# A change to a kernel

A Trainium2 kernel in raw Bass. Each change is traced through the code before it is run; then its result is given, and at the end why.

## The inputs

From the reference program:

~~~python
D_MODEL = 1024
BATCH = 1
SEQ = 256
DEPTH = 2
GRID_W = 64
CTX_LEN = 256
MLA_HEADS = 8
QK_NOPE = 64
QK_ROPE = 32
V_HEAD = 64
Q_LORA = 384
KV_LORA = 256
CONV_CH = 256
CONV_WIDTH = 31
SC_CH = 256
SC_WIDTH = 3
N_BRANCH = 3
D_FF = int(math.ceil(8 * D_MODEL / 3 / 256)) * 256
N_MOD = 6
ROPE_THETA = 10000.0
EPS = 1e-6
Q_BLOCK = 128
Q_A_END = Q_LORA
KV_A_END = Q_A_END + KV_LORA + QK_ROPE
GLU_END = KV_A_END + 2 * CONV_CH
SC_END = GLU_END + 3 * SC_CH
GATE_END = SC_END + N_BRANCH * D_MODEL
IN_COLS = GATE_END
kernel_name = 'hybrid_mla_conformer_shortconv_dit'
_drawn_inputs = setup_inputs
def setup_inputs(seed: int = 0) -> dict:
    key = jax.random.key(seed)
    ks = iter(jax.random.split(key, 32))
    def nrm(shape, scale):
        return jax.random.normal(next(ks), shape, jnp.float32) * scale
    def gain(shape):
        return 1.0 + nrm(shape, 0.02)
    return {
        'x': nrm((BATCH, SEQ, D_MODEL), 1.0),
        'c': nrm((BATCH, D_MODEL), 1.0),
        'ctx': nrm((BATCH, CTX_LEN, D_MODEL), 1.0),
        'c_ctx': nrm((D_MODEL,), 1.0),
        'w_mod': nrm((DEPTH, D_MODEL, N_MOD * D_MODEL), 0.5 * D_MODEL ** -0.5),
        'b_mod': nrm((DEPTH, N_MOD * D_MODEL), 0.01),
        'ln1_g': gain((DEPTH, D_MODEL)),
        'w_in': nrm((DEPTH, D_MODEL, IN_COLS), D_MODEL ** -0.5),
        'q_a_norm_g': gain((DEPTH, Q_LORA)),
        'w_q_b': nrm((DEPTH, Q_LORA, MLA_HEADS * (QK_NOPE + QK_ROPE)), Q_LORA ** -0.5),
        'kv_a_norm_g': gain((DEPTH, KV_LORA)),
        'w_kv_b': nrm((DEPTH, KV_LORA, MLA_HEADS * (QK_NOPE + V_HEAD)), KV_LORA ** -0.5),
        'w_mla_o': nrm((DEPTH, MLA_HEADS * V_HEAD, D_MODEL), (MLA_HEADS * V_HEAD) ** -0.5),
        'conv_dw': nrm((DEPTH, CONV_WIDTH, CONV_CH), CONV_WIDTH ** -0.5),
        'conv_dw_b': nrm((DEPTH, CONV_CH), 0.01),
        'conv_ln_g': gain((DEPTH, CONV_CH)),
        'conv_ln_b': nrm((DEPTH, CONV_CH), 0.01),
        'w_conv_o': nrm((DEPTH, CONV_CH, D_MODEL), CONV_CH ** -0.5),
        'sc_dw': nrm((DEPTH, SC_WIDTH, SC_CH), SC_WIDTH ** -0.5),
        'w_sc_o': nrm((DEPTH, SC_CH, D_MODEL), SC_CH ** -0.5),
        'w_o': nrm((DEPTH, D_MODEL, D_MODEL), D_MODEL ** -0.5),
        'ln2_g': gain((DEPTH, D_MODEL)),
        'w_ff1': nrm((DEPTH, D_MODEL, D_FF), D_MODEL ** -0.5),
        'w_ff3': nrm((DEPTH, D_MODEL, D_FF), D_MODEL ** -0.5),
        'w_ff2': nrm((DEPTH, D_FF, D_MODEL), D_FF ** -0.5),
        'final_g': gain((D_MODEL,)),
    }
def setup_inputs(seed=0):
    import zlib
    import numpy as np
    out = dict(_drawn_inputs(seed))
    spreads = {}
    factors = {'ctx': 4.631,
     'b_mod': 3.288,
     'ln1_g': 5.147,
     'q_a_norm_g': 27.337,
     'w_q_b': 2.718,
     'kv_a_norm_g': 26.359,
     'conv_dw_b': 64.0,
     'conv_ln_g': 200.0,
     'conv_ln_b': 200.0,
     'ln2_g': 21.222,
     'final_g': 23.082}
    for name, (base, spread) in spreads.items():
        noise = np.random.default_rng([zlib.crc32(name.encode()), seed]).standard_normal(out[name].shape)
        drawn = base * np.exp(spread * noise) if base else spread * noise
        out[name] = __import__('jax').numpy.asarray(drawn.astype(out[name].dtype))
    for name, factor in factors.items():
        out[name] = (out[name] * factor).astype(out[name].dtype)
    return out
~~~

## The kernel

This version passes the check below. Parts that the changes do not touch are left out, as marked.

~~~python
import math
from contextlib import ExitStack, contextmanager
import concourse.bass as bass
from concourse import mybir
D = 1024
SEQ = 256
DEPTH = 2
HEADS, NOPE, ROPE, VH = 8, 64, 32, 64
QL, KVL = 384, 256
CH = 256
TAPS, SC_TAPS = 31, 3
FF = 2816
GRID_W = 64
EPS = 1e-6
P = 128
DT = D // P
T = 2 * SEQ
# ... lines 18 to 22 left out
SCALE = (NOPE + ROPE) ** -0.5
CW = P
SLOTS = 4
SLOT = DT * CW
NMOD = 6
MSLOTS = 4
TURN = 16
STEPS = 8
# ... lines 31 to 38 stand in the diff
LN1, LN2, QG, KVG, CB, LNG, LNB, CDW, SCW = 0, 8, 16, 19, 21, 23, 25, 27, 27 + 2 * TAPS
ROWS = SCW + 2 * SC_TAPS
N_VEC = 9 + 1
FING, CVEC = 0, 8
# ... lines 43 to 47 left out
FF_GROUPS = [8, 8, 6]
HEAD_KINDS = ["keys", "queries", "values"]
AHEAD = 3
# ... lines 51 to 65 left out
    def next(self):
        self.n += 1
        return self.now()
@contextmanager
def turns(eng, times, steps):
    before = [(t, t.n, k) for t, k in steps]
    with eng.Fori(0, times) as i:
        for t, _, k in before:
# ... lines 74 to 80 left out
        self.bank, self.done, self.before, self.drained = bank, done, before, drained
class Place:
    def __init__(self):
        self.chunk, self.tiles, self.operand, self.unit, self.duo, self.square, self.added, self.heads, self.gates, self.mod = (Tally() for _ in range(10))
        self.turn = self.layers = 0
        self.uses = [Tally() for _ in range(4)]
        self.ring = 0
        self.z = 0
        self.split_by_slot = False
    def tile(self):
        b = self.ring % 4
        self.ring += 1
        before = self.uses[b].now()
        return Tile(b, self.tiles.next(), before, self.uses[b].next())
    @contextmanager
    def loop(self, eng, times, chunks=0, tiles=0, operands=0, units=0, duos=0, squares=0, heads=0, gates=0, mods=0, extra=()):
        self.ring = 0
# ... lines 98 to 103 left out
        self.ring = 0
def build(nc, x, c, ctx_in, c_ctx, w_mod, b_mod, ln1_g, w_in, q_a_norm_g, w_q_b, kv_a_norm_g,
# ... lines 106 to 110 left out
    with stack:
        def sb(name, shape, dt=F32):
            return stack.enter_context(nc.sbuf_tensor(name, shape, dt))
        def sem(name):
            return stack.enter_context(nc.semaphore(name))
        X = sb("X", [P, DT, T])
        Wraw = sb("Wraw", [P, SLOTS, SLOT])
        Whi = sb("Whi", [P, SLOTS, SLOT], F32R)
        Wlo = sb("Wlo", [P, SLOTS, SLOT], F32R)
        Hhi = sb("Hhi", [P, DT, T], F32R)
        Hlo = sb("Hlo", [P, DT, T], F32R)
# ... lines 122 to 137 left out
        V = sb("V", [P, 4, HEADS * VH])
        SQ, TG = V[:, 0:2, :], V[:, 2:4, :]
        SUM = sb("SUM", [P, T])
        ROOT = sb("ROOT", [P, T])
        RT = sb("RT", [P, 4])
        RSTD = sb("RSTD", [P, T])
        Z = sb("Z", [P, 2, T])
        TAB = sb("TAB", [P, T])
        IDN = sb("IDN", [P, P])
        ONES = sb("ONES", [P, P])
        ROWSEL = sb("ROWSEL", [P, 64])
        PAR = sb("PAR", [P, 4, P])
        MOD = sb("MOD", [P, DEPTH, NMOD * DT, 2])
        AV = sb("AV", [P, DT, 2])
# ... lines 152 to 180 left out
        banks = [stack.enter_context(nc.psum_tensor(f"bank{b}", [P, T], F32)) for b in range(4)]
        S = [stack.enter_context(nc.psum_tensor(f"scores{b}", [P, T], F32)) for b in range(2)]
# ... lines 183 to 206 left out
        mod_done = sem("mod_done")
        tile_done = sem("tile_done")
        drained = [sem(f"drained{b}") for b in range(4)]
        sq_done = sem("sq_done")
        sq_summed = sem("sq_summed")
        root_done = sem("root_done")
        z_done = sem("z_done")
        op_hi = sem("op_hi")
        op_lo = sem("op_lo")
# ... lines 216 to 241 left out
        def parts(kind, slot):
# ... lines 243 to 254 left out
            dst = [w[:, slot, 0:groups * packed_w].rearrange("p (g n) -> p g n", g=groups) for w in (Whi, Wlo)]
# ... lines 256 to 261 left out
        def split_hi(act, at, kind):
# ... lines 263 to 270 left out
            if at.tiles.n:
                act.wait_ge(tile_done, at.tiles.now())
# ... lines 273 to 276 left out
        def split_lo(eng, mine, at, kind):
            slot = at.chunk.n % SLOTS
            if slot % 2 == mine if at.split_by_slot else mine:
                eng.wait_ge(hi_done, at.chunk.now() + 1)
# ... lines 281 to 283 left out
            at.chunk.next()
        NS = [2, 1]
        half = [slice(s * SEQ, (s + 1) * SEQ) for s in range(2)]
        def by_stream(ap, l):
            return ap.rearrange("p (s n) -> p s n", s=2)[:, 0:NS[l], :]
# ... lines 289 to 295 stand in the diff
            for row, v in ((CVEC, c[0]), (CVEC + DT, c_ctx), (FING, final_g)):
                sp.dma_start(PST[row:row + DT, 0, 3 * P:4 * P],
                             v.rearrange("(t p) -> t p", p=P)).then_inc(shared_in, 16)
            def load(w, row0, k, col, width):
                slot, n = at.chunk.n % SLOTS, at.chunk.n
                if at.chunk.var is not None:
                    sp.wait_ge(lo_done[slot], at.chunk.var * (at.chunk.step // SLOTS) + n // SLOTS)
# ... lines 303 to 309 left out
            def mod(l, v, k, stage):
# ... lines 311 to 354 left out
            for l in range(DEPTH):
# ... lines 356 to 435 left out
                for g, n in enumerate(FF_GROUPS):
# ... lines 437 to 448 left out
                    def down(i):
                        for j in range(4):
                            load(w_ff2[l], g0 * P, n, i * (4 * CW) + j * CW, CW)
                            loaded()
# ... lines 453 to 466 left out
        def _(pool):
# ... lines 468 to 474 left out
            pool.memset(ONES[:, :], 1.0).then_inc(consts, 1)
# ... lines 476 to 481 left out
            def clear_sum(roots):
                if roots:
                    pool.wait_ge(root_done, roots)
                v = mark(pool.memset(SUM[:, :], 0.0))
                pool.wait_ge(pool_step, v)
            def add_square(n):
                slot = at.square.n % 2
                if at.added.n:
                    pool.wait_ge(sq_summed, at.added.n)
                pool.wait_ge(sq_done, at.square.n + 1)
# ... lines 492 to 497 stand in the diff
            at.split_by_slot = True
            for _ in range(AHEAD):
                look()
            look("rope")
# ... lines 502 to 505 left out
            for l in range(DEPTH):
# ... lines 507 to 531 left out
                    look(kind)
                with at.loop(pool, 3, chunks=8):
                    for kind in ahead(branch_kinds(l), branch_kinds(l)):
                        look(kind)
# ... lines 536 to 546 stand in the diff
                        for _ in range(4):
                            look()
# ... lines 549 to 561 stand in the diff
                                look()
        @block.scalar
        def _(act):
            at = Place()
            def look(kind="plain"):
                split_hi(act, at, kind)
            def copy_out(dst, n=T, func=ACT.Copy, scale=1.0, m=P):
                t = at.tile()
                act.wait_ge(tile_done, t.done)
                act.activation(dst, banks[t.bank][0:m, 0:n], func, scale=scale).then_inc(drained[t.bank], 1)
                return t
            def square(src, n, i, count):
                slot = at.square.n % 2
                if i >= 2:
                    act.wait_ge(sq_summed, at.added.n + i - 1)
                if i == count - 1 and count > 2:
                    at.added.n += count - 1
                act.activation(SQ[:, slot, 0:n], src, ACT.Square).then_inc(sq_done, 1)
                at.square.next()
            def root(n, width):
                t = at.tile()
                act.wait_ge(tile_done, t.done)
                act.activation(ROOT[:, 0:n], banks[t.bank][:, 0:n], ACT.Sqrt, bias=EPS,
                               scale=1.0 / width).then_inc(root_done, 1)
# ... lines 586 to 601 left out
            def operand(dst, src, z=True, scale=1.0):
# ... lines 603 to 607 left out
            def normed_h(l, mod, n_streams, blocks=range(DT)):
                for k in blocks:
                    at.z += 1
                    act.wait_ge(z_done, at.z)
                    for s in range(n_streams):
                        last = act.activation(Hhi[:, k, half[s]], Z[:, k % 2, half[s]], ACT.Identity,
                                              bias=MOD[:, l, mod * DT + k, s:s + 1])
                    last.then_inc(op_hi, 1)
                    at.operand.next()
# ... lines 617 to 621 left out
            for k in range(DT):
                t = at.tile()
                act.wait_ge(drained[t.bank], t.drained)
# ... lines 625 to 629 left out
            act.wait_ge(sq_summed, DT)
            act.activation(ROOT[:, :], PV[:, :], ACT.Sqrt, bias=EPS, scale=1.0 / D).then_inc(root_done, 1)
# ... lines 632 to 634 left out
            for l in range(DEPTH):
                TQ = NS[l] * SEQ
                nxt = ahead(projection_kinds(l), HEAD_KINDS)
                if l == 0:
                    next(nxt)
                    for part in range(PARTS):
# ... lines 641 to 648 stand in the diff
                    if l or j:
                        step_in()
                    t = at.tile()
                    act.wait_ge(tile_done, t.done)
                    square(banks[t.bank][:, :], T, j, 2)
# ... lines 654 to 658 left out
                for j in range(3):
# ... lines 660 to 662 left out
                    act.wait_ge(tile_done, t.done)
# ... lines 664 to 675 left out
                for j in range(2):
                    step_in()
                    glu.append(at.tile())
# ... lines 679 to 683 left out
                for j in range(2):
                    step_in()
                    product.append(at.tile())
# ... lines 687 to 769 left out
                def group(first_done=None):
# ... lines 771 to 778 left out
                    for j in range(2):
                        look(next(nxt))
                        outs.append(at.tile())
# ... lines 782 to 802 left out
                act.wait_ge(tile_done, at.tiles.now() - 2)
                for k in range(DT):
                    t = outs[DT + k]
                    act.wait_ge(drained[t.bank], t.drained)
                    operand(Hhi[:, k, 0:TQ], G[:, k, 0:TQ], z=False, scale=0.5)
                def residual_squares(m):
# ... lines 809 to 822 stand in the diff
                    if l == 0 and seen in FF_SUMS:
                        mod_row()
                    seen += 1
                for g, n in enumerate(FF_GROUPS):
                    last = g == len(FF_GROUPS) - 1
                    def hidden(i):
                        for j in range(2):
                            look()
                            t = at.tile()
                            act.wait_ge(tile_done, t.done)
                            act.activation(TG[:, j, 0:TQ], banks[t.bank][:, 0:TQ], ACT.Tanh,
                                           scale=0.5).then_inc(gate_tanh, 1)
                            tile_over()
                        for j in range(2):
                            look()
                            t = at.tile()
                            act.wait_ge(drained[t.bank], t.drained)
                            act.activation(Uhi[:, i * 2 + j, 0:TQ], PR[:, j, 0:TQ],
                                           ACT.Copy).then_inc(op_hi, 1)
# ... lines 842 to 852 left out
                        load_sqrt()
                    if last and l == DEPTH - 1:
                        for j in range(8):
                            if j < DT - AHEAD:
# ... lines 857 to 867 stand in the diff
                            at.tile()
                            tile_over()
                        at.ring = 0
                    else:
                        with at.loop(act, 2, chunks=4, tiles=4):
# ... lines 873 to 880 stand in the diff
                last = act.activation(RT[:, j:j + 1], banks[t.bank][:, 0:1], ACT.Sqrt, bias=EPS, scale=1.0 / D)
            last.then_inc(root_done, 1)
            act.wait_ge(fin_root, 1)
            for h in range(2):
                act.wait_ge(fin_turned, h + 1)
                act.activation(X[:, 2 * h, :], BY_TOKEN[0][h][:, :], ACT.Copy,
                               scale=RT[:, 2:3]).then_inc(out_ready, 1)
        @block.vector
        def _(dve):
            at = Place()
            step = Tally()
            add, mult, sub = ALU.add, ALU.mult, ALU.subtract
# ... lines 893 to 895 left out
            def after_all():
                dve.wait_ge(dve_step, step.now())
            def settle():
                after_all()
                if at.operand.n:
                    dve.wait_ge(op_lo, at.operand.now())
            def look(kind="plain"):
                split_lo(dve, 1, at, kind)
            def full():
                t = at.tile()
                dve.wait_ge(tile_done, t.done)
                return t
            def through(t):
                dve.wait_ge(drained[t.bank], t.drained)
# ... lines 910 to 941 left out
            def mod_add_vector(l, v, streams):
                at.turn += 1
                dve.wait_ge(mod_cols, at.turn)
                a = l * NMOD * DT
                for s in range(streams):
                    last = dve.tensor_tensor(
                        MOD[:, l, v * DT:(v + 1) * DT, s].rearrange("p (j b) -> p b j", b=2),
                        PT[:, 0:T // 2].rearrange("p (b j r) -> p b j r", b=2, j=4)[:, :, :, s],
                        PAR[:, 2, a + v * DT:a + (v + 1) * DT].rearrange("p (j b) -> p b j", b=2), add)
                last.then_inc(mod_done, 1)
# ... lines 952 to 961 left out
            def take_root(n, roots):
                t = at.tile()
                settle()
                dve.wait_ge(root_done, roots)
                dve.reciprocal(RSTD[:, 0:n], ROOT[:, 0:n]).then_inc(drained[t.bank], 1)
                through(t)
            def low(dst, src, hi, scale=None, shift=None):
                dve.wait_ge(op_hi, at.operand.now() + 1)
                if scale is not None:
                    ins = [dve.scalar_tensor_tensor(dst, src, scale, hi.bitcast(F32), mult, sub)]
                elif shift is not None:
                    ins = [dve.scalar_tensor_tensor(dst[:, h], src[:, h], b, hi[:, h].bitcast(F32), add, sub)
                           for h, b in shift]
                else:
                    ins = [dve.tensor_tensor(dst, src, hi.bitcast(F32), sub)]
                ins[-1].then_inc(op_lo, 1)
                at.operand.next()
            def gains(l, mod, gain, n_streams, a=0, b=DT):
                settle()
                dve.wait_ge(mod_done, at.turn)
                for s in range(n_streams):
                    mark(dve.scalar_tensor_tensor(AV[:, a:b, s], MOD[:, l, (mod + 1) * DT + a:(mod + 1) * DT + b, s], 1.0,
                                                  PAR[:, l, gain + a:gain + b], add, mult))
            def normed_h(l, mod, n_streams, a=0, b=DT):
                after_all()
                def low_part(k):
                    low(Hlo[:, k, :], Z[:, k % 2, :], Hhi[:, k, :],
                        shift=[(half[s], MOD[:, l, mod * DT + k, s:s + 1]) for s in range(n_streams)])
                for k in range(a, b):
                    settle()
                    for s in range(n_streams):
                        last = dve.scalar_tensor_tensor(Z[:, k % 2, half[s]], X[:, k, half[s]], AV[:, k, s:s + 1],
                                                        RSTD[:, half[s]], mult, mult)
                    last.then_inc(z_done, 1)
# ... lines 996 to 1001 stand in the diff
                for k in range(tiles):
                    settle()
                    dve.scalar_tensor_tensor(Z[:, k % 2, 0:n], G[:, raw0 + k, 0:n],
                                             PAR[:, l, gain + k:gain + k + 1], RSTD[:, 0:n],
                                             mult, mult).then_inc(z_done, 1)
# ... lines 1007 to 1009 left out
            def keep_raw(k, n):
                t = full()
                dve.wait_ge(sq_done, at.square.next())
                dve.tensor_copy(G[:, k, 0:n], banks[t.bank][:, 0:n]).then_inc(drained[t.bank], 1)
            t = full()
            dve.tensor_copy(PAR[:, 3, 0:CVEC + 2 * DT], banks[t.bank][:, 0:CVEC + 2 * DT]).then_inc(
                drained[t.bank], 1)
# ... lines 1017 to 1032 left out
            last.then_inc(drained[t.bank], 1)
# ... lines 1034 to 1037 left out
            dve.wait_ge(root_done, 1)
# ... lines 1039 to 1042 left out
            for l in range(DEPTH):
                TQ = NS[l] * SEQ
                nxt = ahead(projection_kinds(l), HEAD_KINDS)
                if l == 0:
                    next(nxt)
                    for part in range(PARTS):
                        a, b = part * PART, (part + 1) * PART
# ... lines 1050 to 1059 stand in the diff
                    if l or j:
                        step_in()
                    keep_raw(j, T)
                step_in()
# ... lines 1064 to 1069 left out
                dve.tensor_tensor(Z[64:96, 1, :], banks[t.bank][32:64, :], TAB[32:64, :], mult).then_inc(
                    drained[t.bank], 1)
# ... lines 1072 to 1084 left out
                tanh_g.append(at.tile())
# ... lines 1086 to 1107 left out
                for j in range(2):
                    step_in()
                    gates.append(at.tile())
# ... lines 1111 to 1288 left out
                def residual(m, mod):
                    t = full()
                    for s in range(NS[l]):
                        last = dve.scalar_tensor_tensor(X[:, m, half[s]], banks[t.bank][:, half[s]],
                                                        MOD[:, l, m + mod * DT, s:s + 1], X[:, m, half[s]],
                                                        mult, add)
                    last.then_inc(drained[t.bank], 1)
                    return t
# ... lines 1297 to 1316 stand in the diff
                        nonlocal looked
                        look()
                        if l == 0 and looked in FF_FOLDS:
# ... lines 1320 to 1326 stand in the diff
                        free = [at.uses[2 + j].now() for j in range(2)]
                        for j in range(2):
                            look_and_fold()
                            t = full()
                            dve.wait_ge(gate_tanh, at.gates.next())
                            dve.wait_ge(drained[2 + j], free[j])
                            dve.scalar_tensor_tensor(Z[:, j, 0:TQ], TG[:, j, 0:TQ], 1.0, banks[t.bank][:, 0:TQ],
                                                     add, mult).then_inc(drained[t.bank], 1)
                            tile_over()
                        through(t)
                        dve.wait_ge(op_lo, at.operand.now())
                        for j in range(2):
                            look_and_fold()
                            t = full()
                            dve.scalar_tensor_tensor(PR[:, j, 0:TQ], Z[:, j, 0:TQ], 0.5, banks[t.bank][:, 0:TQ],
                                                     mult, mult).then_inc(drained[t.bank], 1)
# ... lines 1343 to 1349 left out
                    else:
                        with at.loop(dve, n // 2, chunks=4, tiles=4, operands=2, gates=2) as i:
                            hidden(i)
                    if g == len(FF_GROUPS) - 1 and l == DEPTH - 1:
                        for j in range(8):
                            through(residual(j, 5))
                            finished(j)
# ... lines 1357 to 1376 stand in the diff
            for h in range(2):
                dve.wait_ge(fin_turned, h + 1)
                dve.tensor_scalar(X[:, 2 * h + 1, :], BY_TOKEN[1][h][:, :], RT[:, 3:4], None,
                                  mult).then_inc(out_scaled, 1)
        @block.tensor
        def _(pe):
            at = Place()
            def new_tile():
                t = at.tile()
                if not isinstance(t.before, int) or t.before > 0:
                    pe.wait_ge(drained[t.bank], t.before)
                return t
            def chunk():
                slot, n = at.chunk.n % SLOTS, at.chunk.n
                if at.chunk.var is None:
                    pe.wait_ge(lo_done[slot], n // SLOTS + 1)
                else:
                    pe.wait_ge(lo_done[slot], at.chunk.var * (at.chunk.step // SLOTS) + (n // SLOTS + 1))
                at.chunk.next()
                return slot
# ... lines 1397 to 1405 left out
            def gemm(slot, width, col, m, k, ops, o0, n, ready=None):
                t = new_tile()
                oh, ol = ops
# ... lines 1409 to 1414 left out
            H, O = (Hhi, Hlo), (Uhi, Ulo)
            def tile_of(m, k, ops, o0, n, ready=None, width=None):
                _, last = gemm(chunk(), width or m, 0, m, k, ops, o0, n, ready)
                last.then_inc(tile_done, 1)
            def tiles_together(slots, ns, ready, before={}, inside={}):
                tiles = [new_tile() for _ in slots]
                for j in range(DT + 1):
                    if j in before:
                        before[j]()
                    if j < DT:
                        pe.wait_ge(op_hi, ready + j + 1)
                        for t, slot, n in zip(tiles, slots, ns):
                            w, dst = slice(j * P, (j + 1) * P), banks[t.bank][:, 0:n]
# ... lines 1428 to 1431 left out
                    if j:
                        pe.wait_ge(op_lo, ready + j)
                        for t, slot, n in zip(tiles, slots, ns):
                            w, dst = slice((j - 1) * P, j * P), banks[t.bank][:, 0:n]
# ... lines 1436 to 1441 stand in the diff
            def total(n, count):
                t, last = new_tile(), (at.square.n - 1) % 2
                if count > 2:
                    at.added.n += count - 1
                    pe.wait_ge(sq_summed, at.added.n)
                    pe.matmul(banks[t.bank][:, 0:n], ONES[:, :], SUM[:, 0:n], start=True, stop=False)
                else:
                    pe.wait_ge(sq_done, at.square.n - 1)
                    pe.matmul(banks[t.bank][:, 0:n], ONES[:, :], SQ[:, 1 - last, 0:n], start=True, stop=False)
                pe.wait_ge(sq_done, at.square.n)
                pe.matmul(banks[t.bank][:, 0:n], ONES[:, :], SQ[:, last, 0:n],
                          start=False, stop=True).then_inc(tile_done, 1)
# ... lines 1454 to 1498 left out
            def mod_turn(blocks=4):
                if at.turn:
                    pe.wait_ge(mod_done, at.turn)
                at.turn += 1
                pe.wait_ge(mod_rows, at.turn)
                for f in range(blocks):
                    last = pe.transpose(PT[:, f * P:(f + 1) * P], ROW[:, f * P:(f + 1) * P], IDN[:, :])
                last.then_inc(mod_cols, 1)
# ... lines 1507 to 1517 left out
            for k in range(DT):
# ... lines 1519 to 1522 left out
                last.then_inc(tile_done, 1)
# ... lines 1524 to 1531 left out
            last.then_inc(tile_done, 1)
# ... lines 1533 to 1535 left out
            mod_turn(1)
            for l in range(DEPTH):
                TQ = NS[l] * SEQ
                o = at.operand.n
                if l == 0:
# ... lines 1541 to 1551 stand in the diff
                    if l == 0 and seen in STEP_AFTER:
                        if seen == STEP_AFTER[0]:
                            pe.wait_ge(mod_rows, at.turn)
                        mod_step()
                        mod_step()
# ... lines 1557 to 1675 left out
                def mla(ready=None):
                    slot = chunk()
                    tiles = [new_tile() for _ in range(2)]
                    for j in range(4):
                        if ready and j == 3:
                            pe.wait_ge(op_lo, ready)
                        for q, t in enumerate(tiles):
                            dst, w = banks[t.bank][:, 0:TQ], slice(j * 2 * CW + q * P, j * 2 * CW + (q + 1) * P)
# ... lines 1684 to 1696 left out
                def group(o0, first_done=None):
# ... lines 1698 to 1701 left out
                    pe.wait_ge(op_lo, at.operand.n)
# ... lines 1703 to 1713 left out
                group(SO0, mean_over_channels)
                group(SO0, squares_over_channels)
                at.operand.n += 2
                for g in range(4, 8):
# ... lines 1718 to 1730 stand in the diff
                    last = g == len(FF_GROUPS) - 1
                    def tile_over():
# ... lines 1733 to 1739 stand in the diff
                        for j in range(done, 4):
                            tile_of(P, DT, H, 0, TQ, o)
                            tile_over()
                        at.operand.next()
# ... lines 1744 to 1750 stand in the diff
                        for _ in range(n // 2 - (1 if g == 0 else 0)):
                            at.ring = 0
                            hidden(0)
                        at.ring = 0
# ... lines 1755 to 1757 left out
                    up = at.operand.n - n
                    def down(tiles):
                        for j in range(tiles):
                            tile_of(P, n, O, 0, TQ, up)
                            tile_over()
                    if last and l == DEPTH - 1:
                        for j in range(8):
                            tile_of(P, n, O, 0, TQ, up)
# ... lines 1766 to 1778 stand in the diff
                    ins = pe.matmul(banks[t.bank][:, 0:1], src[:, j * P:(j + 1) * P], ONES[:, 0:1],
                                    start=start, stop=not start)
                    if not start:
                        ins.then_inc(tile_done, 1)
            at.added.n += DT - 1
            pe.wait_ge(sq_summed, at.added.n)
            by_token(SUM, True)
            turn_out(DT - 1)
            pe.wait_ge(sq_done, at.square.n)
# ... lines 1788 to 1791 left out
def kernel(**inputs):
# ... lines 1793 to 1797 left out
    for name in _INS:
        a = np.ascontiguousarray(inputs[name])
        arrays[f"in_{name}"] = a
        args.append(nc.dram_tensor(f"in_{name}", a.shape, mybir.dt.from_np(a.dtype), kind="ExternalInput").ap())
# ... lines 1802 to 1810 left out
    args.append(nc.dram_tensor("rope", (P, T), mybir.dt.float32, kind="ExternalInput").ap())
    args.append(nc.dram_tensor("out", (1, SEQ, D), mybir.dt.float32, kind="ExternalOutput").ap())
# ... lines 1813 to 1815 left out
~~~

## The check

Each version is built for the chip and then run in the instruction-level simulator with its race detector on. The run must end, and the outputs must be finite and agree with the reference within bounds. A version can fail by a data race, a semaphore race, a deadlock, NaN or inf, wrong values, a read of memory that it has not written, or a refusal by the build. The simulator fills memory that was never written with NaN and refuses most reads of bytes that still belong to an earlier tile.

## Change 1, to the kernel above

~~~diff
--- before.py
+++ after.py
@@ -31,8 +31,9 @@
 STEP_AFTER = (5, 8, 11, 14)
 BRANCH_FOLDS = [10, 11, 18, 19, 22, 23, 26, 27]
 FF_VECTORS = [(0, 5, 2), (1, 0, 2), (1, 1, 2), (1, 2, 1), (1, 3, 1), (1, 4, 1), (1, 5, 1)]
-FF_FOLDS = [4, 5, 6, 8, 9, 10, 12, 13, 14, *range(16, 27), 28, 29, 30, 32, *range(33, 65)]
-FF_SUMS = [14, 24, 34, 42, 50, 58, 66]
+FF_FOLDS = [4, 5, 6, 8, 9, 10, 12, 13, 14, *range(16, 63)]
+FF_SUMS = [14, 24, 32, 40, 48, 56, 64]
+WHOLE = DT - 2
 LAST_BRANCH, LAST_FF = 39, 67
 PARTS = 4
 PART = DT // PARTS
@@ -289,7 +290,7 @@
         def duos_of(l):
             return [(s * SEQ + q * P, 2 * s, 4 - 2 * s) for s in range(NS[l]) for q in range(2)]
         def stat_root(l, k):
-            return 5 * l + k + 1
+            return k + 1 + (1 if l == 0 and k == 4 else 2 if l else 0) + 5 * l
         @block.sync
         def _(sp):
             at = Place()
@@ -492,6 +493,16 @@
                 pool.tensor_tensor(SUM[:, 0:n], SUM[:, 0:n], SQ[:, slot, 0:n], ALU.add).then_inc(sq_summed, 1)
                 at.square.next()
                 at.added.next()
+            def add_halves():
+                for s in range(2):
+                    look()
+                    slot = at.square.n % 2
+                    pool.wait_ge(sq_summed, at.added.n)
+                    pool.wait_ge(sq_done, at.square.n + 1)
+                    pool.tensor_tensor(SUM[:, half[s]], SUM[:, half[s]], SQ[:, slot, half[s]],
+                                       ALU.add).then_inc(sq_summed, 1)
+                    at.square.n += 2
+                    at.added.next()
             def look(kind="plain"):
                 split_lo(pool, 0, at, kind)
             at.square.n, at.added.n = DT, DT
@@ -536,11 +547,14 @@
                 for kind in ahead(branch_kinds(l), ["plain"] * AHEAD):
                     look(kind)
                 clear_sum(stat_root(l, 2))
-                for j in range(DT - 1):
+                for j in range(WHOLE if l == 0 else DT - 1):
                     look()
                     add_square(TQ)
-                look()
-                at.square.next()
+                if l == 0:
+                    add_halves()
+                else:
+                    look()
+                    at.square.next()
                 for g, n in enumerate(FF_GROUPS):
                     last = g == len(FF_GROUPS) - 1
                     with at.loop(pool, n // 2, chunks=4):
@@ -549,13 +563,14 @@
                     if last:
                         clear_sum(stat_root(l, 4))
                     if last:
-                        for j in range(DT - 1):
+                        for j in range(WHOLE if l == 0 else DT - 1):
                             if l < DEPTH - 1 or j < DT - AHEAD:
                                 look()
                             add_square(TQ)
-                        if l < DEPTH - 1:
-                            look()
-                        at.square.next()
+                        if l == 0:
+                            add_halves()
+                        else:
+                            at.square.next()
                     else:
                         with at.loop(pool, 2, chunks=4):
                             for _ in range(4):
@@ -641,8 +656,6 @@
                         normed_h(0, 0, 2, range(part * PART, (part + 1) * PART))
                         if part < PARTS - 1:
                             mod_row(part + 1)
-                else:
-                    normed_h(l, 0, 2)
                 def step_in():
                     look(next(nxt))
                 for j in range(2):
@@ -809,14 +822,54 @@
                     t = at.tile()
                     act.wait_ge(drained[t.bank], t.drained)
                     square(X[:, m, 0:TQ], TQ, m, DT)
+                def seam(next_l, mod):
+                    def half_square(t, m, s):
+                        slot = at.square.n % 2
+                        act.wait_ge(drained[t.bank], t.drained)
+                        if s == 0:
+                            act.wait_ge(sq_summed, at.added.n + m - 1)
+                        act.activation(SQ[:, slot, half[s]], X[:, m, half[s]], ACT.Square).then_inc(sq_done, 1)
+                        at.square.next()
+                    def half_root(s):
+                        t = at.tile()
+                        act.wait_ge(tile_done, t.done)
+                        act.activation(ROOT[:, half[s]], banks[t.bank][:, half[s]], ACT.Sqrt, bias=EPS,
+                                       scale=1.0 / D).then_inc(root_done, 1)
+                    def half_h(k, s):
+                        at.z += 1
+                        act.wait_ge(z_done, at.z)
+                        act.activation(Hhi[:, k, half[s]], Z[:, k % 2, half[s]], ACT.Identity,
+                                       bias=MOD[:, next_l, mod * DT + k, s:s + 1]).then_inc(op_hi, 1)
+                        at.operand.next()
+                    look()
+                    for m in range(WHOLE, DT):
+                        half_square(at.tile(), m, 0)
+                    half_root(0)
+                    t = at.tile()
+                    look()
+                    half_square(t, WHOLE, 1)
+                    for k in range(DT):
+                        half_h(k, 0)
+                        if k == 1:
+                            half_square(at.tile(), WHOLE + 1, 1)
+                        if k == 5:
+                            half_root(1)
+                    for k in range(DT):
+                        half_h(k, 1)
+                    at.added.n += DT
                 load_sqrt()
-                for j in range(DT):
+                if l == 0:
+                    at.ring = 0
+                for j in range(WHOLE if l == 0 else DT):
                     look()
                     residual_squares(j)
-                    if l == 0 and j == 5:
+                    if l == 0 and j == 3:
                         mod_row()
-                root(TQ, D)
-                normed_h(l, 3, NS[l])
+                if l == 0:
+                    seam(l, 3)
+                else:
+                    root(TQ, D)
+                    normed_h(l, 3, NS[l])
                 seen = 0
                 def tile_over():
                     nonlocal seen
@@ -857,11 +910,11 @@
                                 look()
                             residual_squares(j)
                     elif last:
-                        for j in range(8):
+                        for j in range(WHOLE):
                             look()
                             residual_squares(j)
                             tile_over()
-                        at.ring = 0
+                        seam(l + 1, 0)
                     elif l == 0:
                         for j in range(8):
                             look()
@@ -873,8 +926,6 @@
                             for j in range(4):
                                 look()
                                 at.tile()
-                if l < DEPTH - 1:
-                    root(T, D)
             for j in range(2):
                 t = at.tile()
                 act.wait_ge(tile_done, t.done)
@@ -996,6 +1047,37 @@
                     if k > a:
                         low_part(k - 1)
                 low_part(b - 1)
+            def seam(residual, look, l, mod, gain):
+                def half_root(s, roots):
+                    t = at.tile()
+                    settle()
+                    dve.wait_ge(root_done, roots)
+                    dve.reciprocal(RSTD[:, half[s]], ROOT[:, half[s]]).then_inc(drained[t.bank], 1)
+                    through(t)
+                def half_low(k, s):
+                    low(Hlo[:, k, half[s]], Z[:, k % 2, half[s]], Hhi[:, k, half[s]],
+                        shift=[(slice(None), MOD[:, l, mod * DT + k, s:s + 1])])
+                def half_h(s, between):
+                    after_all()
+                    for k in range(DT):
+                        settle()
+                        dve.scalar_tensor_tensor(Z[:, k % 2, half[s]], X[:, k, half[s]], AV[:, k, s:s + 1],
+                                                 RSTD[:, half[s]], mult, mult).then_inc(z_done, 1)
+                        if k:
+                            half_low(k - 1, s)
+                        if k in between:
+                            between[k]()
+                    half_low(DT - 1, s)
+                roots = stat_root(0, 4) if mod else stat_root(1, 0)
+                residual(WHOLE, 0)
+                look()
+                residual(WHOLE + 1, 0)
+                gains(l, mod, gain, 2)
+                half_root(0, roots - 1)
+                residual(WHOLE, 1)
+                half_h(0, {1: lambda: residual(WHOLE + 1, 1), 2: look})
+                half_root(1, roots)
+                half_h(1, {})
             def normed(l, n, tiles, raw0, to, gain):
                 def low_part(k):
                     low(Ulo[:, to + k, 0:n], Z[:, k % 2, 0:n], Uhi[:, to + k, 0:n])
@@ -1050,10 +1132,6 @@
                         mod_add_part(part)
                         gains(0, 0, LN1, 2, a, b)
                         normed_h(0, 0, 2, a, b)
-                else:
-                    normed_h(l, 0, 2)
-                    mod_add_vector(*FF_VECTORS[-1])
-                    dve.wait_ge(mod_done, at.turn)
                 def step_in():
                     look(next(nxt))
                 for j in range(2):
@@ -1297,20 +1375,32 @@
                 def finished(k):
                     dve.tensor_scalar(G[:, k, 0:SEQ], X[:, k, 0:SEQ], PAR[:, 3, FING + k:FING + k + 1], None,
                                       mult).then_inc(fin_z, 1)
-                for j in range(DT):
+                def residual_half(mod):
+                    def of(m, h):
+                        t = full()
+                        dve.scalar_tensor_tensor(X[:, m, half[h]], banks[t.bank][:, half[h]],
+                                                 MOD[:, l, m + mod * DT, h:h + 1], X[:, m, half[h]],
+                                                 mult, add).then_inc(drained[t.bank], 1)
+                    return of
+                if l == 0:
+                    at.ring = 0
+                for j in range(WHOLE if l == 0 else DT):
                     if j == 0:
                         look_and_fold()
-                    if l == 0 and j == 0:
-                        dve.wait_ge(mod_done, at.turn)
-                    if l == 0 and j == DT - 1:
-                        mod_add_vector(0, 4, 2)
+                        if l == 0:
+                            dve.wait_ge(mod_done, at.turn)
                     residual(j, 2)
                     if j:
                         look_and_fold()
-                at.square.n += DT
-                gains(l, 3, LN2, NS[l])
-                take_root(TQ, stat_root(l, 4))
-                normed_h(l, 3, NS[l])
+                    if l == 0 and j == WHOLE - 1:
+                        mod_add_vector(0, 4, 2)
+                if l == 0:
+                    seam(residual_half(2), look_and_fold, l, 3, LN2)
+                else:
+                    at.square.n += DT
+                    gains(l, 3, LN2, NS[l])
+                    take_root(TQ, stat_root(l, 4))
+                    normed_h(l, 3, NS[l])
                 looked = 0
                 for g, n in enumerate(FF_GROUPS):
                     def look_and_fold():
@@ -1320,7 +1410,7 @@
                             fold_channels(FF_FOLDS.index(looked))
                         looked += 1
                     def tile_over():
-                        if l == 0 and looked - 2 in FF_SUMS[:-1]:
+                        if l == 0 and looked - 2 in FF_SUMS:
                             mod_add_vector(*FF_VECTORS[FF_SUMS.index(looked - 2)])
                             dve.wait_ge(mod_done, at.turn)
                     def hidden(i):
@@ -1357,20 +1447,20 @@
                             if j < DT - AHEAD:
                                 look()
                     elif l == 0:
-                        for j in range(8):
+                        last = g == len(FF_GROUPS) - 1
+                        for j in range(WHOLE if last else DT):
                             residual(j, 5)
                             look_and_fold()
                             tile_over()
-                        at.ring = 0
+                        if last:
+                            seam(residual_half(5), look_and_fold, 1, 0, LN1)
+                        else:
+                            at.ring = 0
                     else:
                         with at.loop(dve, 2, chunks=4, tiles=4) as i:
                             for j in range(4):
                                 residual(i * 4 + j, 5)
                                 look()
-                at.square.n += DT
-                if l == 0:
-                    gains(1, 0, LN1, 2)
-                    take_root(T, stat_root(l + 1, 0))
             dve.wait_ge(root_done, stat_root(DEPTH, 0))
             dve.reciprocal(RT[:, 2:4], RT[:, 0:2]).then_inc(fin_root, 1)
             dve.wait_ge(fin_root, 1)
@@ -1436,6 +1526,66 @@
                             last = pe.matmul(dst, Whi[:, slot, w], Hlo[:, j - 1, 0:n], start=False, stop=j == DT)
                             if j == DT:
                                 last.then_inc(tile_done, 1)
+            def half_product(t, slot, k, ops, s, a, b, ready):
+                oh, ol = ops
+                for j in range(a, b):
+                    pe.wait_ge(op_lo, ready + j + 1)
+                    w, dst = slice(j * P, (j + 1) * P), banks[t.bank][:, half[s]]
+                    pe.matmul(dst, Whi[:, slot, w], oh[:, j, half[s]], start=j == 0, stop=False)
+                    pe.matmul(dst, Whi[:, slot, w], ol[:, j, half[s]], start=False, stop=False)
+                    last = pe.matmul(dst, Wlo[:, slot, w], oh[:, j, half[s]], start=False, stop=j == k - 1)
+                return last
+            def seam_tiles(k, ops, ready):
+                slots = [chunk() for _ in range(2)]
+                squares, added = at.square.n, at.added.n
+                def half_total(t, s):
+                    pe.wait_ge(sq_summed, added + DT - 1 + s)
+                    pe.matmul(banks[t.bank][:, half[s]], ONES[:, :], SUM[:, half[s]], start=True, stop=False)
+                    pe.wait_ge(sq_done, squares + DT + 2 * s)
+                    pe.matmul(banks[t.bank][:, half[s]], ONES[:, :], SQ[:, (squares + 1) % 2, half[s]],
+                              start=False, stop=True).then_inc(tile_done, 1)
+                for slot in slots:
+                    half_product(new_tile(), slot, k, ops, 0, 0, k, ready).then_inc(tile_done, 1)
+                latent, t = new_tile(), new_tile()
+                half_product(t, slots[0], k, ops, 1, 0, k // 2, ready)
+                half_total(latent, 0)
+                half_product(t, slots[0], k, ops, 1, k // 2, k, ready).then_inc(tile_done, 1)
+                half_product(new_tile(), slots[1], k, ops, 1, 0, k, ready).then_inc(tile_done, 1)
+                context = new_tile()
+                at.square.n += DT + 2
+                at.added.n += DT
+                return lambda: half_total(context, 1)
+            def staggered_tiles(ready, context_total, third_whole):
+                slots = [chunk() for _ in range(2)]
+                tiles = [new_tile() for _ in range(2)]
+                def together(s, slots, tiles, between=None):
+                    r = ready + s * DT
+                    for j in range(DT + 1):
+                        if j < DT:
+                            pe.wait_ge(op_hi, r + j + 1)
+                            for t, slot in zip(tiles, slots):
+                                w, dst = slice(j * P, (j + 1) * P), banks[t.bank][:, half[s]]
+                                pe.matmul(dst, Whi[:, slot, w], Hhi[:, j, half[s]], start=j == 0, stop=False)
+                                pe.matmul(dst, Wlo[:, slot, w], Hhi[:, j, half[s]], start=False, stop=False)
+                        if j:
+                            pe.wait_ge(op_lo, r + j)
+                            for t, slot in zip(tiles, slots):
+                                w, dst = slice((j - 1) * P, j * P), banks[t.bank][:, half[s]]
+                                last = pe.matmul(dst, Whi[:, slot, w], Hlo[:, j - 1, half[s]], start=False, stop=j == DT)
+                                if s and j == DT:
+                                    last.then_inc(tile_done, 1)
+                        if j == 4 and between:
+                            between()
+                together(0, slots, tiles, context_total)
+                slots.append(chunk())
+                tiles.append(new_tile())
+                if third_whole:
+                    half_product(tiles[2], slots[2], DT, (Hhi, Hlo), 0, 0, DT, ready)
+                    together(1, slots, tiles)
+                else:
+                    half_product(tiles[2], slots[2], DT, (Hhi, Hlo), 0, 0, DT - 1, ready)
+                    together(1, slots[:2], tiles[:2])
+                    half_product(tiles[2], slots[2], DT, (Hhi, Hlo), 0, DT - 1, DT, ready).then_inc(tile_done, 1)
             def first_tiles(ns, ready, before={}, inside={}):
                 slots = [chunk() for _ in ns]
                 tiles_together(slots, ns, ready, before, inside)
@@ -1541,11 +1691,11 @@
                     first_tiles((T, T, TQ), o, {1: lambda: first_steps(1), 2: lambda: first_steps(2), 4: lambda: first_steps(3)},
                                 {1: lambda: mod_turn(1), 2: lambda: mod_turn(1), 4: lambda: mod_turn(1)})
                 else:
-                    first_tiles((T, T, TQ), o)
+                    staggered_tiles(o, context_total, False)
+                    o += DT
+                    at.operand.n += DT
                 seen = AHEAD
                 at.square.n += 2
-                if l:
-                    mod_turn(2)
                 def projection(n, m=P):
                     nonlocal seen
                     tile_of(m, DT, H, 0, n, o)
@@ -1718,13 +1868,17 @@
                     group(CO0, sum_branch if l == 0 and g == BRANCH_FOLDS[-1] // 4 + 1 else None)
                 o = at.operand.n
                 at.operand.n += DT
+                if l == 0:
+                    at.ring = 0
                 first_tiles((TQ,) * 2, o)
-                for j in range(2, DT):
+                for j in range(2, WHOLE if l == 0 else DT):
                     tile_of(P, DT, H, 0, TQ, o)
-                    if l == 0 and j == 6:
-                        mod_turn(2)
-                at.square.n += DT
-                total(TQ, DT)
+                if l == 0:
+                    mod_turn(2)
+                    context_total = seam_tiles(DT, H, o)
+                else:
+                    at.square.n += DT
+                    total(TQ, DT)
                 o = at.operand.n
                 at.operand.n += DT
                 for g, n in enumerate(FF_GROUPS):
@@ -1733,7 +1887,7 @@
                         nonlocal seen
                         if l == 0 and seen in FF_SUMS:
                             sum_channels(FF_SUMS.index(seen))
-                        if l == 0 and seen - 1 in FF_SUMS[:-1]:
+                        if l == 0 and seen - 1 in FF_SUMS:
                             mod_turn(2)
                         seen += 1
                     def hidden(done):
@@ -1744,7 +1898,12 @@
                         at.operand.next()
                     if g == 0:
                         at.ring = 0
-                        first_tiles((TQ,) * AHEAD, o)
+                        if l == 0:
+                            staggered_tiles(o, context_total, True)
+                            o += DT
+                            at.operand.n += DT
+                        else:
+                            first_tiles((TQ,) * AHEAD, o)
                         seen = AHEAD
                         hidden(AHEAD)
                     if l == 0:
@@ -1766,13 +1925,13 @@
                             if j:
                                 turn_out(j - 1)
                     elif l == 0:
-                        down(8)
+                        down(WHOLE if last else DT)
+                        if last:
+                            context_total = seam_tiles(n, O, up)
                     else:
                         with at.loop(pe, 2, chunks=4, tiles=4):
                             down(4)
-                at.square.n += DT
-                if l < DEPTH - 1:
-                    total(T, DT)
+            at.square.n += DT
             sums, last = [new_tile() for _ in range(2)], (at.square.n - 1) % 2
             def by_token(src, start):
                 for j, t in enumerate(sums):
~~~

### Trace

1. The diff in order.
- `FF_FOLDS`, `FF_SUMS`: respaced; `WHOLE = 6` added.
- `stat_root`: new numbering of `root_done`.
- Pool: `add_halves` adds `SQ` halves into `SUM`, with `sq_summed`; the loops shorten to 6 for layer 0.
- ACT: `seam` does half squares, half roots and half `Hhi`; the old `root`/`normed_h` go for layer 0's end and layer 1's start.
- DVE: `seam` with half roots, half `Z`, half `Hlo`; `residual_half`; `at.square.n += DT` moves into the `else`, and the one at the layer end goes.
- PE: `half_product`, `seam_tiles`, `staggered_tiles`; `at.square`, `at.added` and `at.operand` amounts change; the `mod_turn` calls move and a ring reset is added.

2. Constants. `FF_FOLDS` had 9+11+3+1+32 = 56 entries and now has 9+47 = 56. `FF_SUMS[2] = 32` needs 24 folds; the 24th is at 30. The last, 64, needs 56; the 56th is at 62. Last-group tiles before the seam are 60..65, so 64 is summed and 65 runs `mod_turn(2)`. On DVE, tile 65 has `looked` = 66, and `looked - 2` = 64 matches. This closes.

3. Root numbers. Layer 0 has roots 1 to 4, then halves 5 and 6: `stat_root(0, 4)` = 4+1+1 = 6. The second seam gives 7 and 8: `stat_root(1, 0)` = 1+2+5 = 8. `stat_root(1, 4)` = 12 and `stat_root(2, 0)` = 13. DVE's `half_root(0, roots - 1)` and `half_root(1, roots)` wait 5 then 6, later 7 then 8. These agree with ACT's increments.

4. Does the bank ring agree? From `ring = 0`, six whole tiles use banks 0,1,2,3,0,1. The seam uses 2 (m6 s0), 3 (m7 s0), 0 (latent total), 1 (m6 s1), 2 (m7 s1), 3 (context total). ACT calls `at.tile()` in that order: two in the first loop, `half_root(0)`, `t`, one at `k == 1`, one at `k == 5`. DVE takes residual 6, residual 7, root, residual 6, residual 7, root. PE's `tile_done` increments follow too: `half_total(latent, 0)` precedes the end of `t`, and the context total fires at `j == 4` of `together(0)`, before any staggered tile finishes.

5. Accumulation in staggered banks. `start=j == 0` of half 1 clears the whole bank's bits, as the Trainium skill's PSUM page says, but not data. For tiles 0 and 1 half 0 is finished by then. Tile 2 with `third_whole` finishes half 0 first; otherwise it uses half 0 only, with nothing else in its bank. No open group loses its bits.

6. Could `Hhi` half 0 be overwritten while PE still reads the old H? `half_h(k, 0)` follows `half_root(0)`, which waits for the latent total; both half-0 products precede it on PE. Half 1 is written after `half_root(1)`, which waits for the context total, after all half-1 products. Ordered.

7. Deadlock at `k == 1`? ACT increments `op_hi` for k=1, then waits in `half_square` for DVE's `residual(7, 1)`. DVE at k=1 publishes Z, runs `half_low(0)` needing only `op_hi` of k=0, then runs that residual, which needs only PE's tile in bank 2, freed by the residual of m6 s0. Both proceed.

8. Square slots and counts, with base b. Whole squares are b..b+5; halves are b+6 (m6 s0), b+7 (m7 s0), b+8 (m6 s1), b+9 (m7 s1). ACT waits `sq_summed` at added+5 and added+6 before overwriting slots; the s=1 writes come later on ACT, behind the same waits. Pool waits `sq_done` b+7, then b+9, reading the m6 halves. PE waits b+8 and b+10 and reads the m7 slot. Each seam is therefore 10 squares and 8 adds. Pool ends at b+10 and PE does `at.square.n += DT + 2`. ACT calls `at.square.next()` ten times.

9. Does DVE count those ten? It has its own `Place`, used in
`dve.wait_ge(sq_done, at.square.next())`
inside `keep_raw`. Previously each layer did `at.square.n += DT` after the attention residuals and again after the feed-forward. Now the first stands only under `else`, with layer 0 calling `seam(...)`; the second is deleted. DVE's `seam`, `residual_half` and the layer-0 loop contain no `at.square`. The two seams contribute 20 squares to `sq_done` and 0 to DVE's tally.

10. The consequence in layer 1. If the count at the first attention seam is c on every engine, `sq_done` reaches c+20 after both seams. The first layer-1 `keep_raw(0, T)` should wait for c+21, and waits for c+1. ACT's `seam` has already posted far more than that before layer 1's normalized input exists. So the wait is always already met; the next, c+2, likewise.

11. Does another line order the pair? ACT for the same tile runs `act.wait_ge(tile_done, t.done)` and `square(banks[t.bank][:, :], T, j, 2)`, reading the bank and incrementing only `sq_done`. DVE runs `full()`, which waits for the same `tile_done`, then `tensor_copy(G[:, k, 0:n], banks[t.bank][:, 0:n])` from the same bank. For j=0 both are released by one PE increment, with nothing between ACT's read and DVE's read. The Trainium skill's PSUM page counts reads by ScalarE and VectorE of one bank and quadrant as a collision, reads against reads included.

12. The release is also affected. `keep_raw` increments `drained[t.bank]`, and PE's `new_tile` waits only on that before reusing the bank. Formerly the increment came after ACT's square; now it can come while ACT still reads. Whether PE meets a `sq_done` wait before that reuse depends on projection lines left out, but the ACT/DVE conflict stands without it.

13. Remaining checks. Looks: ACT 6+2, DVE 6+2, Pool 6+2, matching eight chunks. Operands: 16 `op_hi` and 16 `op_lo` per seam; PE adds `DT` twice. `SUM` is cleared after `stat_root(0, 4)` = 6, past both half totals. These agree.

14. Weighing: the split itself is consistently counted on ACT, Pool and PE. DVE's square tally is 20 short in layer 1, on every schedule, which removes the order between ACT's square and DVE's copy of one PSUM bank. Wrong values could follow only from a reuse behind that same fault. The expected first failure is the unordered bank access at layer 1's first kept tiles.

Verdict before the run: it fails with a data race (chance of passing: 7 in 100).

### Result

The version failed with a data race.

~~~text
PsumBankConflict: PSUM bank conflict (core 0): DVE READ(bank0) and the earlier Activation READ(bank0) both use PSUM bank 0, partitions 0-31, and nothing orders them: the earlier instruction is Activation instruction #463 and engine DVE is only synchronized with Activation instructions through #462.
Prior Instruction I-2424 : ACT Activation wait:S[tile_done]>=179 out=[dt.float32@V_set+512:[[2048, 128], [1, 512]]] in=[dt.float32@bank0_set:[[512, 128], [1, 512]], 0, 1, 0] func=ActivationFunctionType.Square  update:S[sq_done]++1
Current Instruction I-5105 : DVE TensorCopy wait:S[sq_done]>=14 out=[dt.float32@G_set:[[4096, 128], [1, 512]]] in=[dt.float32@bank0_set:[[512, 128], [1, 512]]]  update:S[drained0]++1
~~~

## Trying a fix

Steps 9 to 11 found this fault. DVE's `TensorCopy` waits for `sq_done` 14, its tally being 13; two seams add 20, so Activation #463's square is number 34. Each DVE `seam` must add `DT + 2`; placing it there mends both calls.

~~~diff
--- before.py
+++ after.py
@@ -1079,4 +1079,5 @@
                 half_root(1, roots)
                 half_h(1, {})
+                at.square.n += DT + 2
             def normed(l, n, tiles, raw0, to, gain):
                 def low_part(k):
~~~

The first layer-1 copy now waits for 34, the increment of Activation's square of the same bank, and the second for 35, so the reads are ordered. ACT needs only `tile_done` to post them, so no cycle arises. Layer 1's own counts of roots, operands and added squares agree in the printed lines. What remains is a second fault in layer 1 hidden behind this stop, or a dependence on the tally in left-out lines; both look unlikely. Chance of passing: 86 in 100.

The patched version passed the check.

The pass bears out the restored order in the simulator; the patched version was not run on a chip. The patch cures the fault, keeps the whole change and restores only the order that the earlier kernel had. The forecast's "ACT needs only `tile_done`" is too narrow: `step_in()` runs before each of these two layer-1 squares, and `split_hi` is partly left out. "Each DVE `seam` must add" is too strict: the addition could stand at the two calls.

## Why change 1 failed

Each engine's tally is only a Python count, so a wait on a shared semaphore stands for the increment meant only if that count follows the increments of the engine that posts them. `keep_raw` takes its number from `at.square.next()`. Before the change, the two `at.square.n += DT` lines per layer kept it level with ACT's squares, and the wait ordered DVE's copy behind ACT's read.

The fault can show on a chip too: the Trainium skill's PSUM page says that a ScalarE read and a VectorE read of one bank and quadrant at the same time raise `PSUM_COLLISION` and mostly return wrong data. No chip run is shown.

The trace in hindsight. The forecast before the first run was right: steps 9 to 11 decide the case and name the pair of instructions in the message. The recounts hold: 56 folds, half roots 5 to 8, and ten squares and eight adds per seam.

Step 10's c+1 agrees with the message for c = 13. Step 12's early release of the bank rested partly on left-out projection lines, as it said, and was not reported separately. The patched version removes it, since `drained` is again posted after the matching square. Step 14's "only from a reuse" does not hold on a chip, where colliding reads can themselves return wrong data. The pass also supports steps 4, 7 and 8 in the simulator.

To carry over. When a change replaces a block that advanced a per-engine count of a shared semaphore, recount that tally on every engine that later waits by it, including one that makes none of the counted increments itself.
